# A change to a kernel

A Trainium2 kernel in raw Bass. Each change is traced through the code before it is run; then its result is given, and at the end why.

## The inputs

From the reference program:

~~~python
D_MODEL = 2048
BATCH = 1
SEQ = 256
DEPTH = 1
CHUNK = 64
HEAD_DIM = 64
N_HEADS_SWA = 16
N_KV_SWA = 4
N_HEADS_FOX = 16
WINDOW = 128
WINDOW_CHUNKS = WINDOW // CHUNK
Q_BLOCK = 128
ROPE_THETA = 10000.0
D_FF = 5632
CONV_W = 3
EPS = 1e-5
NEG_INF = -1e30
MIX_WIDTH = (N_HEADS_SWA + N_HEADS_FOX) * HEAD_DIM
SWA_Q = N_HEADS_SWA * HEAD_DIM
SWA_KV = N_KV_SWA * HEAD_DIM
FOX_W = N_HEADS_FOX * HEAD_DIM
IN_SPLITS = (SWA_Q, SWA_KV, SWA_KV, FOX_W, FOX_W, FOX_W, N_HEADS_FOX)
IN_WIDTH = SWA_Q + 2 * SWA_KV + 3 * FOX_W + N_HEADS_FOX
kernel_name = "hymba_swa_sink_fox_convffn"
_drawn_inputs = setup_inputs
def setup_inputs(seed: int = 0) -> dict:
    key = jax.random.key(seed)
    ks = jax.random.split(key, 14)
    f32 = jnp.float32
    x = jax.random.normal(ks[0], (BATCH, SEQ, D_MODEL), f32)
    norm_mix = 1.0 + 0.02 * jax.random.normal(ks[1], (DEPTH, D_MODEL), f32)
    w_in = jax.random.normal(ks[2], (DEPTH, D_MODEL, IN_WIDTH), f32) * D_MODEL ** -0.5
    sinks = 0.5 * jax.random.normal(ks[3], (DEPTH, N_HEADS_SWA), f32)
    b_f = jax.random.uniform(ks[4], (DEPTH, N_HEADS_FOX), f32, 1.0, 5.0)
    w_o = jax.random.normal(ks[5], (DEPTH, MIX_WIDTH, D_MODEL), f32) * MIX_WIDTH ** -0.5
    norm_ffn = 1.0 + 0.02 * jax.random.normal(ks[6], (DEPTH, D_MODEL), f32)
    w_up = jax.random.normal(ks[7], (DEPTH, D_MODEL, 2 * D_FF), f32) * D_MODEL ** -0.5
    conv_w = jax.random.normal(ks[8], (DEPTH, CONV_W, 2 * D_FF), f32) * CONV_W ** -0.5
    conv_b = 0.01 * jax.random.normal(ks[9], (DEPTH, 2 * D_FF), f32)
    w_down = jax.random.normal(ks[10], (DEPTH, D_FF, D_MODEL), f32) * D_FF ** -0.5
    norm_final = 1.0 + 0.02 * jax.random.normal(ks[11], (D_MODEL,), f32)
    return {"x": x, "norm_mix": norm_mix, "w_in": w_in, "sinks": sinks, "b_f": b_f,
            "w_o": w_o, "norm_ffn": norm_ffn, "w_up": w_up, "conv_w": conv_w,
            "conv_b": conv_b, "w_down": w_down, "norm_final": norm_final}
def setup_inputs(seed=0):
    import zlib
    import numpy as np
    out = dict(_drawn_inputs(seed))
    spreads = {}
    factors = {'norm_mix': 5.78, 'sinks': 8.0, 'norm_ffn': 3.85, 'conv_b': 8.0, 'norm_final': 2.909}
    for name, (base, spread) in spreads.items():
        noise = np.random.default_rng([zlib.crc32(name.encode()), seed]).standard_normal(out[name].shape)
        drawn = base * np.exp(spread * noise) if base else spread * noise
        out[name] = __import__('jax').numpy.asarray(drawn.astype(out[name].dtype))
    for name, factor in factors.items():
        out[name] = (out[name] * factor).astype(out[name].dtype)
    return out
~~~

## The kernel

This version passes the check below. Parts that the changes do not touch are left out, as marked.

~~~python
import numpy as np
import concourse.bass as bass
from concourse import mybir
from contextlib import ExitStack
F32 = mybir.dt.float32
R32 = mybir.dt.float32r
ALU = mybir.AluOpType
ACT = mybir.ActivationFunctionType
AX = mybir.AxisListType
P = 128
D = 2048
S = 256
KB = D // P
MT = S // P
HD = 64
# ... lines 16 to 20 left out
QSCALE = HD ** -0.5
# ... lines 22 to 34 left out
GROUPS = D // 512
DOWN_TILES = FB // 2
T_QUAD = 8
QUAD_TILES = 16
VALUE_TILES = tuple(range(12, 16))
T_WO = T_QUAD + QUADS * QUAD_TILES
PAIRS = KB // 2
# ... lines 42 to 48 stand in the diff
SUMS_AFTER = ((9, 10, 11, 13, 14, 15, 17, 18, 19, 20), (4, 5, 7, 8, 9, 10, 12, 13, 14, 15))
EXTRA = 2
COMBINE = {0: (0,), 1: (1, 2), 2: (3,), 3: (4,)}
A11, A21, A12, A22 = (0, 0), (0, 1), (1, 0), (1, 1)
S2, S4, S3, S1 = range(4)
def down_plan():
# ... lines 55 to 61 left out
DOWN = down_plan()
DOWN_END = len(DOWN)
T_END = T_DOWN + DOWN_END
# ... lines 65 to 111 left out
class Steps:
    def __init__(self, eng, sem):
        self.eng, self.sem, self.base, self.k, self.i, self.per = eng, sem, 0, 0, 0, 0
# ... lines 115 to 120 left out
    def done(self, ins):
        ins.then_inc(self.sem, 1)
        self.k += 1
    def wait(self):
        self.eng.wait_ge(self.sem, self.i * self.per + (self.base + self.k))
# ... lines 126 to 134 left out
def program(nc, x, norm_mix, w_in, sinks, b_f, w_o, norm_ffn, w_up, conv_w, conv_b, w_down, norm_final,
            ident_c, tri_c, mask_b_c, cos_c, sin_c, out):
    ctx = ExitStack()
    with ctx:
# ... lines 139 to 142 left out
        def sem(name):
            return ctx.enter_context(nc.semaphore(name))
# ... lines 145 to 147 left out
        nat = sb("nat", [P, MT, D])
# ... lines 149 to 210 left out
        gfin = sb("gfin", [P, D])
# ... lines 212 to 223 left out
        z_gain = sb("z_gain", [P, MT, 512])
# ... lines 225 to 227 left out
        pj = ps("pj", [P, 4, 512])
# ... lines 229 to 236 left out
        p5, p6, p7, p8 = tr_ps[:, 1], pj[:, 0], pj[:, 1], pj[:, 3]
        d_w = [sem(f"d_w{i}") for i in range(RING + EXTRA)]
        t_done = [sem(f"t_done{i}") for i in range(2)]
        tsum_s = sem("tsum_s")
        d_x = [sem(f"d_x{i}") for i in range(4)]
        d_id, d_nrm, d_cnv, d_cst, d_tab, d_gf, d_out = (sem(n) for n in (
            "d_id", "d_nrm", "d_cnv", "d_cst", "d_tab", "d_gf", "d_out"))
        hi_done, lo_done, mm_done = sem("hi_done"), sem("lo_done"), sem("mm_done")
        hi_part, lo_part = sem("hi_part"), sem("lo_part")
        act_step, dve_step, pool_step = sem("act_step"), sem("dve_step"), sem("pool_step")
        cst_t, cst_c = sem("cst_t"), sem("cst_c")
        x_t, xhi, xlo = sem("x_t"), sem("xhi"), sem("xlo")
        d_bias = sem("d_bias")
        vf_s, trig_s = sem("vf_s"), sem("trig_s")
        half_s, kq_s, evac_d, evac_a = sem("half_s"), sem("kq_s"), sem("evac_d"), sem("evac_a")
        ones_s = sem("ones_s")
        rms1_root, rms1_done, diag_done, rms1_ps, r1b_done = (sem(n) for n in (
            "rms1_root", "rms1_done", "diag_done", "rms1_ps", "r1b_done"))
        f_abs, f_ln, nlf_s, fcum_ps, fcum_s, nft_ps, nft_s, nft_out, bias_s = (sem(n) for n in (
            "f_abs", "f_ln", "nlf_s", "fcum_ps", "fcum_s", "nft_ps", "nft_s", "nft_out",
            "bias_s"))
        tri_s, kta_s, swap_s, krope_s, nsink_s, quad_s, fq_s = (sem(n) for n in (
            "tri_s", "kta_s", "swap_s", "krope_s", "nsink_s", "quad_s", "fq_s"))
        va_s, never_s, sa_s, sf_s, maxa_s, expa_s, read_s, negmax_s, exp_s, proba_s, prob_s = (sem(n) for n in (
            "va_s", "never_s", "sa_s", "sf_s", "maxa_s", "expa_s", "read_s", "negmax_s", "exp_s", "proba_s", "prob_s"))
        pt_s, d_pa, d_pf, pv_s, mixhi_s, mixlo_s = (sem(n) for n in ("pt_s", "d_pa", "d_pf", "pv_s", "mixhi_s", "mixlo_s"))
        y_s, yturn_s, yhi_s, ylo_s, ysq_s, y2_tot, y2_root, r2_s, r2_out, d_r2 = (sem(n) for n in (
            "y_s", "yturn_s", "yhi_s", "ylo_s", "ysq_s", "y2_tot", "y2_root", "r2_s", "r2_out", "d_r2"))
        d_y = [sem(f"d_y{i}") for i in range(2)]
        pad_s, moved_s, moved_d, u_s, c0_s, conv_s, silu_s, gated_s, ghi_s, glo_s = (sem(n) for n in (
            "pad_s", "moved_s", "moved_d", "u_s", "c0_s", "conv_s", "silu_s", "gated_s", "ghi_s", "glo_s"))
        s_fp, shi_s, slo_s, first_s, comb_s = (sem(n) for n in (
# ... lines 269 to 274 stand in the diff
        r2_dram = nc.dram_tensor("r2_dram", (MT, SIDE, BLOCK), F32).ap()
        win = w_in[0].rearrange("(t c p) n -> t p c n", p=P, c=4)
        wo = w_o[0].rearrange("(t c p) n -> t p c n", p=P, c=2)
        wup = w_up[0].rearrange("(t c p) n -> t p c n", p=P, c=2)
        wdn = w_down[0].rearrange("(t c p) n -> t p c n", p=P, c=2)
        def narrow(t, slot):
            return t[:, slot, 0:TILE].rearrange("p (c n) -> p c n", c=4)
# ... lines 282 to 292 left out
        rows = flat[:, D:D + 5 * P].rearrange("p (j n) -> p j n", j=5)
# ... lines 294 to 305 left out
        ss3 = small[:, 8:16].rearrange("p (m g) -> p m g", m=2)
        part3 = small[:, 16:18]
        root3 = small[:, 18:20]
        r3 = small[:, 20:22]
# ... lines 310 to 320 left out
        def _(sp):
            def load_x(c):
                for m in range(MT):
                    sp.dma_start(nat[:, m, c * 512:(c + 1) * 512],
                                 x[0, m * P:(m + 1) * P, c * 512:(c + 1) * 512]).then_inc(d_x[c], 16)
            def load(t, slot, dst, src):
                sp.wait_ge(lo_done, t - (RING - 1))
                sp.dma_start(dst, src).then_inc(d_w[slot], 16)
            def blocks_out(part, q, landed):
                c0, n = quarters[part]
                sp.wait_ge(pt_s, q * 3 + (part + 1))
                for a in range(SIDE):
                    sp.dma_start(flat[:, c0 + a * n * BLOCK:c0 + (a + 1) * n * BLOCK],
                                 prob_t[a * BLOCK:(a + 1) * BLOCK, c0:c0 + n * P].rearrange("p (b x) -> p b x", b=SIDE)).then_inc(landed, 16)
# ... lines 335 to 344 left out
            for kt in range(4):
                va_slot, ka_slot = 2 * kt % RING, (2 * kt + 1) % RING
                if kt == 0:
                    load_x(0)
                    sp.dma_start(rows[0:KB, 0], norm_mix.rearrange("a (b p) -> (a b) p", p=P)).then_inc(d_nrm, 16)
                if 2 * kt >= RING:
                    sp.wait_ge(lo_done, 2 * kt - (RING - 1))
                sp.dma_start(with_gates(raw, va_slot)[:, :, 0:256], win[kt][:, :, COL_VA:COL_VA + 256]).then_inc(d_w[va_slot], 16)
                sp.dma_start(with_gates(raw, va_slot)[:, :, 256:VA_COLS], win[kt][:, :, COL_F:COL_F + NH]).then_inc(d_w[va_slot], 16)
                if 2 * kt >= RING:
                    sp.wait_ge(lo_done, 2 * kt + 1 - (RING - 1))
                sp.dma_start(narrow(raw, ka_slot), win[kt][:, :, COL_KA:COL_KA + 256]).then_inc(d_w[ka_slot], 16)
                if kt < 3:
                    load_x(kt + 1)
            for dst, src in ((cos_t[:], cos_c), (sin_t[:], sin_c), (tri_f[:], tri_c), (mask_b[:], mask_b_c)):
                sp.dma_start(dst, src).then_inc(d_tab, 16)
            def quad(j, attend):
                for n, col in enumerate((COL_QA, COL_KF, COL_QF, COL_VF)):
                    load_unit(j, n, j * 256 + col, attend)
                    if n == 2:
                        sp.wait_ge(nft_out, 16)
                        sp.wait_ge(fcum_s, 1)
                        sp.wait_ge(trig_s, 2)
                        sp.dma_start(key_bias[:, bass.ds(j * 4, 4), P:384],
                                     nft_dram[bass.ds(j * 4, 4)].partition_broadcast(P)).then_inc(d_bias, 16)
            quad(0, False)
            with sp.Fori(1, QUADS) as j:
                quad(j, True)
            def y_out(s):
                if s in WO_LAST:
                    n = WO_LAST.index(s)
                    sp.wait_ge(yturn_s, n + 1)
                    for a in range(SIDE):
                        c0 = n % 2 * 1024 + a * 256
                        sp.dma_start(flat[:, c0:c0 + 256],
# ... lines 380 to 393 left out
            with sp.Fori(1, UP_PAIRS) as j:
                up_loads(j, False)
            for t, (g, kind, part, kt) in enumerate(DOWN):
                if t < RING:
                    sp.wait_ge(lo_done, T_DOWN + t - (RING - 1))
                elif raw_before(t):
                    sp.wait_ge(lo_done, T_DOWN + raw_before(t)[-1] + 1)
                else:
                    sp.wait_ge(glo_s, UP_PAIRS)
                dst = down_raw(t)[:, 0:TILE]
                if kind == "plain" or part == 0:
                    sp.dma_start(dst.rearrange("p (c n) -> p c n", c=2),
                                 wdn[kt][:, :, (2 * g + part) * 512:(2 * g + part + 1) * 512]).then_inc(d_w[raw_slot(t)], 16)
                elif part == 1:
                    sp.dma_start(dst[:, 512:TILE], wdn[kt][:, 1, (2 * g + 1) * 512:(2 * g + 2) * 512]).then_inc(d_w[raw_slot(t)], 16)
                else:
                    j = sums_index(t - part)
# ... lines 411 to 423 stand in the diff
        @block.gpsimd
        def _(pool):
            pool.memset(ones[:], 1.0).then_inc(ones_s, 1)
            pool.wait_ge(d_x[1], 32)
            for j in range(3):
                pool.dma_start(rows[0:2 * FB, 1 + j], conv_w[0, j].rearrange("(b p) -> b p", p=P)).then_inc(d_cnv, 16)
# ... lines 430 to 437 left out
            def one_at_a_time(turn, step, i):
                if 5 * turn + step > 0:
                    pool.wait_ge(t_done[i], 16 * (5 * turn + step))
                pool.wait_ge(mm_done, turn_tile(turn, 2 * step + i))
# ... lines 442 to 447 left out
            def weight_sums(turn):
# ... lines 449 to 458 left out
                for i in range(2):
# ... lines 460 to 462 left out
                    pool.dma_start(t13_dram[j].rearrange("p (c n) -> p c n", c=2), w[:, :, right],
                                   accum_op=ALU.add).then_inc(t_done[i], 16)
                for i in range(2):
                    j = 2 * turn + i
                    one_at_a_time(turn, 3, i)
                    pool.dma_start(t42_dram[j, :, 512:TILE], t13_dram[j, :, 0:512], accum_op=ALU.add).then_inc(t_done[i], 16)
                for i in range(2):
                    j = 2 * turn + i
                    one_at_a_time(turn, 4, i)
                    pool.dma_start(t42_dram[j, :, 0:512], t42_dram[j, :, 512:TILE], accum_op=ALU.add).then_inc(t_done[i], 16)
# ... lines 473 to 493 left out
            pool.wait_ge(z_s, 8)
            pool.dma_start(gfin[:], norm_final.partition_broadcast(P)).then_inc(d_gf, 16)
        @block.scalar
        def _(act):
            act.dma_start(ident[:], ident_c).then_inc(d_id, 16)
            act.dma_start(rows[KB:2 * KB, 0], norm_ffn.rearrange("a (b p) -> (a b) p", p=P)).then_inc(d_nrm, 16)
            st = Steps(act, act_step)
            def split_hi(t, slot, paired=False):
                act.wait_ge(d_w[slot], (t - slot) * (16 // RING) + (48 if slot % 2 == 0 else 16))
                act.wait_ge(mm_done, t - (RING - 1))
                if paired:
                    ins = act.activation(side_by_side(slot)[:, :, 0], narrow(raw, slot), ACT.Copy)
                else:
                    ins = act.activation(hi[:, slot, 0:TILE], raw[:, slot, 0:TILE], ACT.Copy)
                ins.then_inc(hi_done, 1)
            def split_hi_early(t):
                slot, n = t % RING, SLOT if t % 2 == 0 else TILE
                act.wait_ge(d_w[slot], (t // RING + 1) * (32 if t % 2 == 0 else 16))
                if t >= RING:
                    act.wait_ge(mm_done, t - (RING - 1))
                act.activation(hi[:, slot, 0:n], raw[:, slot, 0:n], ACT.Copy).then_inc(hi_done, 1)
            def split_hi_part(t, c):
                act.wait_ge(d_w[t], 32)
                ins = act.activation(with_gates(hi, t)[:, c], with_gates(raw, t)[:, c], ACT.Copy)
                ins.then_inc(hi_done if c == 3 else hi_part, 1)
            def input_hi(c):
                act.wait_ge(x_t, c // 2 + 1)
                act.activation(act_hi[:, c], x_banks[c][:, 0:S], ACT.Copy, scale=g1[:, c:c + 1]).then_inc(xhi, 1)
            def square(m):
                for c in range(4):
                    act.wait_ge(d_x[c], 32)
                if m > 0:
                    st.wait()
                st.done(act.activation(flat[:, 0:D], nat[:, m, :], ACT.Square, accum_out=ss1[:, m:m + 1]))
            act.wait_ge(cst_t, 1)
            act.activation(cst[:, 0:2 * KB], pj[:, 3, 0:2 * KB], ACT.Copy).then_inc(cst_c, 1)
# ... lines 530 to 557 left out
            def cross_half(pair, dst):
                act.activation(dst[:], pj[:, 2 * pair:2 * pair + 2, S:2 * S], ACT.Copy).then_inc(half_s, 1)
            def values():
                act.activation(vf[:, 0], pj[:, 2, S:2 * S], ACT.Copy, scale=r1c[:, 0:1])
                act.activation(vf[:, 1], pj[:, 3, S:2 * S], ACT.Copy, scale=r1c[:, 1:2]).then_inc(evac_a, 1)
            act.wait_ge(pad_s, 1)
            st.wait()
            act.activation(root1, ss1, ACT.Sqrt, bias=eps, scale=1.0 / D).then_inc(rms1_root, 1)
            split_hi(T_QUAD, 0)
            act.wait_ge(rms1_done, 1)
            act.wait_ge(mm_done, T_QUAD - 1)
# ... lines 569 to 575 left out
            st.wait()
            act.activation(fg[:, 3], fg[:, 2], ACT.Ln, bias=1.0).then_inc(f_ln, 1)
            act.wait_ge(mm_done, T_QUAD)
            cross_half(1, rope_a)
            act.wait_ge(rms1_ps, 1)
            act.activation(r1b[:], sc_ps[:, 0, 0:S], ACT.Copy).then_inc(r1b_done, 1)
            def attention(s, q):
                if s == SOFTMAX:
                    act.wait_ge(maxa_s, q + 1)
                    for i in range(8):
                        act.activation(prob_a[:, i], sc_a[:, i], ACT.Exp, bias=stat_a[:, 0, i:i + 1],
                                       accum_out=stat_a[:, 1, i:i + 1])
                    act.activation(stat_a[:, 3], stat_a[:, 2], ACT.Exp).then_inc(expa_s, 1)
                if s in ACT_EXP:
                    p = ACT_EXP[s]
                    act.wait_ge(negmax_s, q * 2 + (p + 1))
                    for t, (c0, c1) in enumerate(((0, 128), (128, 384))):
                        for h in range(2):
                            pr = prob_f[:, p, h, c0:c1]
                            ins = act.activation(pr, pr, ACT.Exp, bias=stat_f[:, p, 0, 2 * t + h:2 * t + h + 1],
                                                 accum_out=stat_f[:, p, 1, 2 * t + h:2 * t + h + 1])
                    ins.then_inc(exp_s, 1)
                if s == EVACUATE:
                    for n, chunk in enumerate((0, 8)):
                        act.wait_ge(pv_s, q * 2 + (n + 1))
                        act.activation(mix_hi[:, bass.ds(q * 2 + chunk, 2), :].rearrange("p a n -> p (a n)"), tr_ps[:, n],
                                       ACT.Copy).then_inc(mixhi_s, 1)
            def quad(j, attend):
                for s in range(QUAD_TILES):
                    if s in (8, 12):
                        act.wait_ge(mm_done, j * QUAD_TILES + (T_QUAD + s))
# ... lines 607 to 613 left out
                    if s == 4:
                        act.wait_ge(mm_done, j * QUAD_TILES + (T_QUAD + 4))
# ... lines 616 to 625 left out
                    elif s == 2:
                        act.wait_ge(krope_s, 1)
                        for h in range(2):
                            for e in range(2):
                                act.activation(kta[h * 64:h * 64 + 64, e::2, :], qa[e * 64:e * 64 + 64],
                                               ACT.Copy).then_inc(kta_s, 1)
                    elif s == 1:
                        act.wait_ge(nft_ps, 1)
                        act.activation(nft[:].rearrange("p (m b i) -> p m i b", m=MT, b=SIDE),
                                       sc_ps[0:NH, 1, 0:S].rearrange("p (m i b) -> p m i b", m=MT, b=SIDE),
                                       ACT.Copy).then_inc(nft_s, 1)
                        act.wait_ge(fcum_ps, 1)
                        act.activation(fcum[:].rearrange("p a n -> p (a n)"), tr_ps[:, 0, 0:MT * NH], ACT.Copy,
                                       scale=-1.0).then_inc(fcum_s, 1)
                        act.wait_ge(evac_a, 1)
                        act.activation(va[0:64, 1], va[64:128, 0], ACT.Copy).then_inc(va_s, 1)
                        act.activation(va[64:128, 1], va[0:64, 2], ACT.Copy).then_inc(va_s, 1)
                        act.wait_ge(cst_t, 2)
                        act.activation(cst[:, 2 * KB:384], tr_ps[:, 1, 128:480], ACT.Copy).then_inc(cst_c, 1)
# ... lines 645 to 647 left out
                    if s == 15:
                        act.wait_ge(mm_done, j * QUAD_TILES + (T_QUAD + 16))
# ... lines 650 to 653 left out
            def y_squares(n):
                if n > 0:
                    act.wait_ge(ysq_s, MT * n)
                for m in range(MT):
                    act.wait_ge(y_s, 2 * n + m + 1)
                    act.activation(ysq[:, m], nat[:, m, n * 512:(n + 1) * 512], ACT.Square,
                                   accum_out=ss2[:, m, n:n + 1]).then_inc(ysq_s, 1)
            def y_hi_turned(n):
                act.wait_ge(d_y[n % 2], (n // 2 + 1) * PARTS_Y)
                for b in range(4):
                    k = 4 * n + b
                    act.activation(act_hi[:, k].rearrange("p (a x) -> p a x", a=SIDE), y_turned[n % 2][:, b], ACT.Copy, scale=g2[:, k:k + 1]).then_inc(yhi_s, 1)
# ... lines 666 to 672 left out
            def root_of_squares(s):
                if s == 1:
                    act.wait_ge(y2_tot, 1)
                    act.activation(root2, tot2, ACT.Sqrt, bias=eps, scale=1.0 / D).then_inc(y2_root, 1)
# ... lines 677 to 683 left out
            def move_blocks(j, v, first, last, tiles_done):
                act.wait_ge(mm_done, tiles_done)
                if not (isinstance(j, int) and 2 * j + v == 0):
                    act.wait_ge(u_s, step_of(j, v, 2, 0))
                for i in range(first, last):
                    a, b = divmod(i, SIDE)
                    rows = up_banks[v][a * BLOCK:(a + 1) * BLOCK].rearrange("p m (w b i) -> p m w b i", w=4, b=SIDE)[:, :, :, b]
                    ins = act.activation(moved[b * BLOCK:(b + 1) * BLOCK, :, a % 2, a // 2::2].rearrange("p w m i -> p m w i"), rows, ACT.Copy)
                return ins
            def conv_first(j, v, pair):
# ... lines 694 to 696 left out
                for w in range(2 * pair, 2 * pair + 2):
                    act.activation(conv_o[:, v, w], ub[:, w, 2:S + 2], ACT.Identity, scale=tap(2, j * 4 + (w + v * FB)),
# ... lines 699 to 703 left out
            def gated_hi(j):
                act.wait_ge(gated_s, j + 1)
                act.activation(g_hi[:, bass.ds(j * 4, 4), :].rearrange("p a n -> p (a n)"),
                               conv_o[:, 1].rearrange("p w n -> p (w n)"), ACT.Copy).then_inc(ghi_s, 1)
# ... lines 708 to 714 left out
            def up_step(j, v, first):
                for s in range(UP_TILES):
# ... lines 717 to 721 left out
                    elif not first:
# ... lines 723 to 734 left out
            def squares(n):
                if n > 0:
                    act.wait_ge(zsq_s, n)
                for m in range(MT):
                    act.wait_ge(z_s, 2 * n + (m + 5))
                    ins = act.activation(z_gain[:, m], nat[:, m, n * 512:(n + 1) * 512], ACT.Square,
                                         accum_out=ss3[:, m, n:n + 1])
                ins.then_inc(zsq_s, 1)
            def down_hi(t):
                slot = t % RING
                g, kind, part, kt = DOWN[t]
                c0 = 512 if kind == "sums" and part == 1 else 0
                act.wait_ge(d_w[raw_slot(t)], slot_loads(t))
                act.wait_ge(mm_done, T_DOWN + t - (RING - 1))
                act.activation(hi[:, slot, c0:TILE], down_raw(t)[:, c0:TILE], ACT.Copy).then_inc(hi_done, 1)
            def sums_hi(q):
                act.wait_ge(s_fp, 4 * q + 4)
                act.activation(s_hi[:, q], sums[:, 0:384], ACT.Copy)
                act.activation(g_hi[:, 2 * SUM_KT[q], P:2 * P], sums[:, 384:512], ACT.Copy).then_inc(shi_s, 1)
            last_step = (UP_PAIRS - 1, 1)
            half = SIDE * SIDE // 2
            for t in range(DOWN_END):
                if t == 6:
                    act.activation(small[:, 24:25], eps, ACT.Sqrt)
                if t + LEAD < DOWN_END:
# ... lines 760 to 772 left out
                for g in range(2):
                    if t == SUMS_END[g]:
                        act.wait_ge(mm_done, T_DOWN + SUMS_END[g])
                        if g == 0:
                            act.wait_ge(slo_s, len(SUM_KT))
                        act.activation(sums_of[g], p1, ACT.Copy).then_inc(first_s, 1)
                if t == SUMS_END[1]:
                    squares(0)
                if t == SUMS_END[1] + 1:
                    squares(1)
                if t == SUMS_END[1] + 3:
# ... lines 784 to 799 stand in the diff
            def split_lo(t, slot, paired=False):
                dve.wait_ge(hi_done, t + 1)
                if paired:
                    both = side_by_side(slot)
                    dve.tensor_tensor(both[:, :, 1], narrow(raw, slot), both[:, :, 0].bitcast(F32),
                                      ALU.subtract).then_inc(lo_done, 1)
# ... lines 806 to 817 left out
            def input_lo(c):
                dve.wait_ge(xhi, c + 1)
                dve.scalar_tensor_tensor(act_lo[:, c], x_banks[c][:, 0:S], g1[:, c:c + 1],
                                         act_hi[:, c].bitcast(F32), ALU.mult, ALU.subtract).then_inc(xlo, 1)
            dve.memset(small[:, 92:93], 0.0).then_inc(z_s, 4)
# ... lines 823 to 840 left out
            dve.tensor_scalar(nsink[:], nsink[:], -1.0, None, ALU.mult).then_inc(nsink_s, 1)
# ... lines 842 to 849 left out
            for m in range(MT):
                dve.tensor_scalar(diag[:, m], ident[:], r1c[:, m:m + 1], None, ALU.mult).then_inc(diag_done, 1)
            dve.wait_ge(d_tab, 64)
            dve.tensor_copy(tri[:], tri_f[:]).then_inc(tri_s, 1)
            def join_halves(pair, dst, n):
                dve.wait_ge(half_s, n)
                dve.tensor_tensor(dst[:], dst[:], pj[:, 2 * pair:2 * pair + 2, 0:S], ALU.add).then_inc(evac_d, 1)
                dve.wait_ge(evac_d, n)
            def rope(dst, scale):
                st.done(dve.scalar_tensor_tensor(rope_a[:], rope_a[:], scale,
                                                 cos_r[:].unsqueeze(1).broadcast_to([P, 2, S]), ALU.mult, ALU.mult))
                st.done(dve.tensor_tensor(swap[:], swap[:], sin_r[:].unsqueeze(1).broadcast_to([P, 2, S]), ALU.mult))
                st.wait()
                return dve.tensor_tensor(dst[:], rope_a[:], swap[:], ALU.add)
            split_lo(T_QUAD, 0)
            dve.wait_ge(evac_a, 1)
            for m in range(MT):
                st.done(dve.scalar_tensor_tensor(fg[:, 0, m], pj[:, m, 256:VA_COLS], r1c[:, m:m + 1],
                                                 bf_b[:], ALU.mult, ALU.add))
            st.wait()
            dve.scalar_tensor_tensor(fg[:, 1], fg[:, 0], -1.0, fg[:, 0], ALU.mult, ALU.max).then_inc(f_abs, 1)
            st.done(dve.tensor_scalar(fg[:, 4], fg[:, 0], 0.0, None, ALU.min))
# ... lines 872 to 874 left out
            st.wait()
            st.done(dve.tensor_tensor(fg[:, 5], fg[:, 3], fg[:, 4], ALU.subtract))
            st.wait()
# ... lines 878 to 882 left out
            dve.tensor_tensor(cos_r[:], cos_t[:], r1b[:], ALU.mult).then_inc(trig_s, 1)
            dve.tensor_tensor(sin_r[:], sin_t[:], r1b[:], ALU.mult).then_inc(trig_s, 1)
            dve.wait_ge(trig_s, 2)
            def turn_quarters(part):
                c0, n = quarters[part]
                rows = flat[:, c0:c0 + n * P].rearrange("p (k b i) -> p b k i", k=n, b=SIDE)
                cols = prob_t[:, c0:c0 + n * P].rearrange("p (b k i) -> p b k i", k=n, b=SIDE)
                dve.transpose(cols, rows).then_inc(pt_s, 1)
            def attention(s, q):
                if s == SOFTMAX:
# ... lines 893 to 895 left out
                    st.done(dve.tensor_reduce(stat_a[:, 0], sc_a, AX.X, ALU.max, negate=True))
                    st.wait()
                    st.done(dve.tensor_tensor(stat_a[:, 0], stat_a[:, 0], nsv, ALU.min))
                    st.wait()
# ... lines 900 to 916 left out
                if s == DVE_NORM_A:
                    dve.wait_ge(expa_s, q + 1)
                    st.done(dve.tensor_tensor(stat_a[:, 1], stat_a[:, 1], stat_a[:, 3], ALU.add))
                    st.wait()
                    st.done(dve.reciprocal(stat_a[:, 4], stat_a[:, 1]))
                    st.wait()
                    dve.tensor_tensor(prob_a, prob_a, stat_a[:, 4].unsqueeze(2).broadcast_to([P, 8, P]),
                                      ALU.mult).then_inc(proba_s, 1)
# ... lines 925 to 932 left out
                if s in DVE_NORM:
# ... lines 934 to 936 left out
                    st.wait()
# ... lines 938 to 952 left out
            def quad(j, attend):
                for s in range(QUAD_TILES):
                    if s in (8, 12):
                        pair, dst, scale = (1, kf, 1.0) if s == 8 else (0, qf, QSCALE)
                        join_halves(pair, dst, j * 3 + (3 if s == 8 else 4))
                        dve.scalar_tensor_tensor(dst[:], dst[:], scale, r1b[:].unsqueeze(1).broadcast_to([P, 2, S]), ALU.mult,
                                                 ALU.mult).then_inc(kq_s, 1)
# ... lines 960 to 977 left out
                    if s == BIAS:
# ... lines 979 to 982 left out
                        dve.tensor_tensor(kb[:, :, 2 * P:384], kb[:, :, 2 * P:384], mask, ALU.add).then_inc(bias_s, 1)
# ... lines 984 to 1034 left out
            def scale_rows():
                st.wait()
                for pair in range(2):
                    rows = ub[:, 2 * pair:2 * pair + 2, 2:S + 2]
                    dve.tensor_tensor(rows, rows, r2b[:].unsqueeze(1).broadcast_to([P, 2, S]), ALU.mult).then_inc(u_s, 1)
            def conv_rest(j, v, pair):
# ... lines 1041 to 1044 left out
                st.wait()
                for w in range(2 * pair, 2 * pair + 2):
                    dve.scalar_tensor_tensor(conv_o[:, v, w], ub[:, w, 0:S], tap(0, j * 4 + (w + v * FB)),
                                             conv_o[:, v, w], ALU.mult, ALU.add).then_inc(conv_s, 1)
            def gate(j):
                dve.wait_ge(silu_s, j + 1)
                dve.wait_ge(conv_s, j * 8 + 8)
                dve.tensor_tensor(conv_o[:, 1], conv_o[:, 0], conv_o[:, 1], ALU.mult).then_inc(gated_s, 1)
# ... lines 1053 to 1092 left out
            def down_lo(t):
                slot = t % RING
                g, kind, part, kt = DOWN[t]
                c0 = 512 if kind == "sums" and part == 1 else 0
# ... lines 1097 to 1099 left out
            def add_values(q):
# ... lines 1101 to 1105 left out
                dve.tensor_tensor(whole[:], g_hi[:, blocks].rearrange("p b n -> p (b n)").bitcast(F32),
                                  g_lo[:, blocks].rearrange("p b n -> p (b n)").bitcast(F32), ALU.add).then_inc(s_fp, 1)
# ... lines 1108 to 1114 left out
                dve.tensor_tensor(sums[:, 0:P], sums[:, 2 * P:3 * P], whole[:, 3 * P:4 * P], ALU.add).then_inc(s_fp, 1)
# ... lines 1116 to 1122 left out
            def combine(g, step):
                whole, sums = wholes[g], sums_of[g]
                c11, c21, c12, c22 = [nat[:, m, (2 * g + n) * 512:(2 * g + n + 1) * 512] for n in range(2) for m in range(2)]
                if step == 0:
                    dve.wait_ge(mm_done, T_DOWN + SUMS_END[g])
                    dve.tensor_tensor(c11, p2, c11, ALU.add).then_inc(comb_s, 1)
                    dve.tensor_tensor(c21, p4, c21, ALU.add).then_inc(comb_s, 1)
# ... lines 1130 to 1135 left out
                if step == 1:
                    dve.wait_ge(comb_s, 8 * g + 1)
                    dve.tensor_tensor(c11, c11, sums[:], ALU.add).then_inc(z_s, 1)
                    dve.wait_ge(comb_s, 8 * g + 3)
                    dve.wait_ge(z_s, 4 * g + 5)
                    dve.tensor_tensor(sums[:], whole[:], p7, ALU.subtract).then_inc(comb_s, 1)
                if step == 2:
                    dve.tensor_tensor(c12, c12, whole[:], ALU.add).then_inc(comb_s, 1)
                    dve.wait_ge(comb_s, 8 * g + 4)
                    dve.tensor_tensor(c21, c21, sums[:], ALU.subtract).then_inc(z_s, 1)
                if step == 3:
                    dve.wait_ge(comb_s, 8 * g + 4)
                    dve.tensor_tensor(c22, c22, sums[:], ALU.add).then_inc(comb_s, 1)
                    dve.wait_ge(comb_s, 8 * g + 5)
                    dve.tensor_tensor(c12, p5, c12, ALU.add).then_inc(comb_s, 1)
                if step == 4:
                    dve.wait_ge(comb_s, 8 * g + 6)
                    dve.tensor_tensor(c22, p5, c22, ALU.add).then_inc(comb_s, 1)
            def make_z(n, m):
                cols = nat[:, m, n * 512:(n + 1) * 512]
                dve.tensor_tensor(cols, (p3, p8)[m], cols, ALU.add).then_inc(z_s, 1)
            def gain(n):
                dve.wait_ge(zsq_s, n + 1)
                for m in range(MT):
                    ins = dve.tensor_tensor(nat[:, m, n * 512:(n + 1) * 512], nat[:, m, n * 512:(n + 1) * 512],
                                            gfin[:, n * 512:(n + 1) * 512], ALU.mult)
# ... lines 1162 to 1168 left out
            dve.wait_ge(mm_done, T_DOWN)
            for t in range(DOWN_END):
# ... lines 1171 to 1178 left out
                if t + LEAD < DOWN_END:
# ... lines 1180 to 1193 left out
                if t == GROUP_END[0]:
                    dve.wait_ge(mm_done, T_DOWN + GROUP_END[0])
                    dve.wait_ge(comb_s, 8)
                    for m in range(MT):
                        make_z(1, m)
# ... lines 1199 to 1201 left out
                if t == SUMS_END[1] + 5:
                    gain(1)
                if t == SUMS_END[1] + 6:
                    gain(2)
                if t == SUMS_END[1] + 7:
                    dve.tensor_reduce(small[:, 26:28], ss3[:, :, 0:3], AX.X, ALU.add).then_inc(z_tot, 1)
# ... lines 1208 to 1226 stand in the diff
            def warm(count):
                for n in range(count):
                    pe.matmul(pj[:, 2, 0:P], ones[:], ones[:], start=True, stop=True)
            warm(WARM)
            pe.wait_ge(d_id, 16)
            def turn_x_pair(pr):
                pe.wait_ge(d_x[pr // 2], 32)
                for c in (2 * pr, 2 * pr + 1):
                    if c >= 4:
                        pe.wait_ge(xlo, c - 3)
                    for m in range(MT):
                        ins = pe.transpose(x_banks[c][:, m * P:(m + 1) * P], nat[:, m, c * P:(c + 1) * P], ident[:])
# ... lines 1239 to 1254 left out
            def features(t, slot, pair, kt, first):
# ... lines 1256 to 1266 left out
                ins.then_inc(mm_done, 1)
            def tokens(t, slot, kt, first, scores_ready):
# ... lines 1269 to 1282 left out
                ins.then_inc(mm_done, 1)
            def values_and_gates(kt):
# ... lines 1285 to 1299 left out
                ins.then_inc(mm_done, 1)
# ... lines 1301 to 1323 left out
            def scores_a():
                for g, chunks, keys in ((0, (0, 3), (0, 128)), (1, (1, 2), (0, 64))):
                    for p in range(2):
                        for c in range(2):
                            for h in range(2):
                                half, c0 = slice(h * HD, (h + 1) * HD), g * 256 + p * P
                                n = 64 if chunks[c] == 0 else P
                                dst = sc_ps[c * 64:c * 64 + 64, h, c0:c0 + P].rearrange("q (b i) -> q i b", b=SIDE)
# ... lines 1332 to 1425 left out
            for s, (n, pair) in enumerate(WO_ORDER):
# ... lines 1427 to 1449 left out
                ins.then_inc(mm_done, 1)
                attention(s + NEXT, QUADS - 1)
            def up_step(j, v, first):
                if not first:
                    pe.wait_ge(moved_s, step_of(j, v, 1, -1))
                elif v == 1:
                    pe.wait_ge(y_s, MT * GROUPS)
                for s in range(UP_TILES):
# ... lines 1458 to 1470 left out
                    ins.then_inc(mm_done, 1)
# ... lines 1472 to 1479 left out
            def down_plain(t):
                g, kind, half, kt = DOWN[t]
                wh, wl = wide(hi, t % RING), wide(lo, t % RING)
                banks = ((p2, p4), (p3, p8))[half]
# ... lines 1484 to 1494 left out
            def down(t, tiles):
                g, kind, half, kt = DOWN[t]
                for c in range(2):
                    for m in tiles:
                        b, cols = 2 * kt + c, slice(m * P, (m + 1) * P)
                        bank = ((p2, p4), (p3, p8))[half][m]
# ... lines 1501 to 1503 left out
            def down_sums(t):
# ... lines 1505 to 1518 left out
                elif part == 1:
                    hi2(p3, *s_part(S4), wh[:, 1], start=q == 0)
                elif part == 2:
# ... lines 1522 to 1530 left out
                elif part == 1:
                    ins = lo1(p3, s_part(S4)[0], wl[:, 1])
                elif part == 2:
# ... lines 1534 to 1539 left out
            for t in range(DOWN_END - LAST):
# ... lines 1541 to 1545 left out
                if DOWN[t][1:3] == ("sums", 0) and kt == SUM_KT[0]:
# ... lines 1547 to 1549 left out
                    else:
                        pe.wait_ge(comb_s, 8)
                        pe.wait_ge(z_s, 8)
                if g == 0 and kind == "sums" and part == 1:
                    pe.wait_ge(slo_s, SUM_KT.index(kt) + 1)
                if kind == "plain":
                    ins = down_plain(t)
                else:
                    ins = down_sums(t)
                ins.then_inc(mm_done, 1)
            for m in range(MT):
# ... lines 1561 to 1566 stand in the diff
    pos = np.arange(S)
    inv = (1.0 / (np.float32(10000.0) ** (np.arange(HD // 2, dtype=np.float32) * np.float32(2.0 / HD)))).astype(np.float32)
    ang = (pos.astype(np.float32)[None, :] * inv[:, None]).astype(np.float32)
    cos, sin = np.cos(ang).astype(np.float32), np.sin(ang).astype(np.float32)
    tri = np.triu(np.ones((P, P), np.float32))
    q, k = np.arange(P)[:, None], np.arange(S)[None, :]
    def mask(valid):
        both = np.concatenate([valid(q, k[:, :P]), valid(q + P, k)], axis=1)
# ... lines 1575 to 1583 left out
def kernel(**inputs):
# ... lines 1585 to 1591 left out
    result = nc.dram_tensor("result", (1, S, D), F32, kind="ExternalOutput").ap()
    program(nc, *args, result)
    return run_bass_kernel_spmd(nc, [arrays], core_ids=[0]).results[0]["result"]
~~~

## The check

Each version is built for the chip and then run in the instruction-level simulator with its race detector on. The run must end, and the outputs must be finite and agree with the reference within bounds. A version can fail by a data race, a semaphore race, a deadlock, NaN or inf, wrong values, a read of memory that it has not written, or a refusal by the build. The simulator fills memory that was never written with NaN and refuses most reads of bytes that still belong to an earlier tile. The race detector takes semaphore waits and drains, with what follows from them, as order. Queue order serves between TensorE's matmuls and transposes, except in the row-tile case below; on another engine it does not order a compute instruction's write after an earlier compute instruction's read, whatever the distance. It also counts as data races, when nothing orders them, two engines on one PSUM bank and 32-partition quadrant, reads included; two matmuls from different row tiles of one tiling mode into one bank and quadrant; and two Pool instructions in which different Q7 cores both read or both write the same 16 partitions, the cores being counted from each operand's start partition. A wait on an engine's compute instruction covers its earlier compute instructions. Most reads of SBUF or PSUM bytes last written under another tensor's name are refused, padding included.

## Change 1, to the kernel above

~~~diff
--- before.py
+++ after.py
@@ -42,7 +42,7 @@
 T_UP = T_WO + GROUPS * PAIRS
 UP_TILES = 8
 T_DOWN = T_UP + UP_PAIRS * 2 * UP_TILES
-OUT_CUTS = (0, 512, 1024, 1536, D)
+OUT_CUTS = (0, 448, 896, 1536, D)
 LAST = RING
 SUM_KT = tuple(range(4, 14))
 PLAIN_KT = tuple(kt for kt in range(DOWN_TILES) if kt not in SUM_KT)
@@ -269,6 +269,7 @@
             "s_fp", "shi_s", "slo_s", "first_s", "comb_s"))
         z_s, zsq_s, z_tot, z_root, z_rms, fin_a, fin_d, part_s, last_s = (sem(n) for n in (
             "z_s", "zsq_s", "z_tot", "z_root", "z_rms", "fin_a", "fin_d", "part_s", "last_s"))
+        seeded_s = sem("seeded_s")
         t13_dram = nc.dram_tensor("t13_dram", (TSUMS, P, TILE), F32).ap()
         t42_dram = nc.dram_tensor("t42_dram", (TSUMS, P, TILE), F32).ap()
         nft_dram = nc.dram_tensor("nft_dram", (NH, S), F32).ap()
@@ -411,13 +412,13 @@
                     sp.wait_ge(tsum_s, j + 1)
                     sp.dma_start(dst, (t13_dram, t42_dram)[part - 2][j]).then_inc(d_w[raw_slot(t)], 16)
             for m in range(MT):
-                for k in (1, 0, 2, 3):
-                    if k == 0 and m == 1:
+                for k in (2, 0, 1, 3):
+                    if k == 1 and m == 1:
                         continue
-                    if k == 0:
-                        sp.wait_ge(fin_a, 1)
+                    if k < 2:
+                        sp.wait_ge(fin_a, 2 * m + k + 1)
                     else:
-                        sp.wait_ge(fin_d, 3 * m + k)
+                        sp.wait_ge(fin_d, 2 * m + k - 1)
                     cols = slice(OUT_CUTS[k], OUT_CUTS[k + 1])
                     sp.dma_start(out[0, m * P:(m + 1) * P, cols], nat[:, m, cols]).then_inc(d_out, 16)
             sp.wait_ge(d_out, 128)
@@ -784,16 +785,20 @@
                     squares(2)
             act.wait_ge(part_s, 1)
             for m in range(MT):
-                act.wait_ge(z_s, 2 * 3 + m + 5)
-                act.activation(gfin[:, m * 512:(m + 1) * 512], nat[:, m, 3 * 512:D], ACT.Square, accum_out=ss3[:, m, 3:4]).then_inc(zsq_s, 1)
+                if m == 0:
+                    act.wait_ge(z_s, 2 * 3 + 5)
+                else:
+                    act.wait_ge(last_s, 2)
+                z = (nat[:, 0, 3 * 512:D], p8)[m]
+                act.activation(gfin[:, m * 512:(m + 1) * 512], z, ACT.Square, accum_out=ss3[:, m, 3:4]).then_inc(zsq_s, 1)
                 act.wait_ge(zsq_s, 4 + m)
                 act.activation(root3[:, m:m + 1], ss3[:, m, 3:4], ACT.Sqrt, bias=part3[:, m:m + 1],
                                scale=1.0 / D).then_inc(z_root, 1)
                 act.wait_ge(z_rms, m + 4)
-                act.activation(nat[:, m, 0:OUT_CUTS[1]], nat[:, m, 0:OUT_CUTS[1]], ACT.Copy,
-                               scale=r3[:, m:m + 1]).then_inc(fin_a, 1)
-            act.wait_ge(fin_a, 2)
-            act.dma_start(out[0, P:2 * P, 0:OUT_CUTS[1]], nat[:, 1, 0:OUT_CUTS[1]]).then_inc(d_out, 16)
+                for c0, c1 in zip(OUT_CUTS[0:2], OUT_CUTS[1:3]):
+                    act.activation(nat[:, m, c0:c1], nat[:, m, c0:c1], ACT.Copy, scale=r3[:, m:m + 1]).then_inc(fin_a, 1)
+            act.wait_ge(fin_a, 4)
+            act.dma_start(out[0, P:2 * P, OUT_CUTS[1]:OUT_CUTS[2]], nat[:, 1, OUT_CUTS[1]:OUT_CUTS[2]]).then_inc(d_out, 16)
         @block.vector
         def _(dve):
             st = Steps(dve, dve_step)
@@ -1208,19 +1213,25 @@
                     dve.wait_ge(z_tot, 1)
                     dve.tensor_scalar(part3, small[:, 26:28], 1.0 / D, EPS, ALU.mult, ALU.add).then_inc(part_s, 1)
             dve.wait_ge(comb_s, 16)
+            dve.wait_ge(mm_done, T_END - LAST)
+            dve.tensor_tensor(p8, p8, nat[:, 1, 3 * 512:D], ALU.add).then_inc(seeded_s, 1)
+            c0, c1 = OUT_CUTS[2:4]
             for m in range(MT):
-                dve.wait_ge(last_s, m + 1)
-                make_z(3, m)
-                dve.wait_ge(z_s, 2 * 3 + m + 5)
-                st.done(dve.tensor_tensor(z_gain[:, m], nat[:, m, 3 * 512:D], gfin[:, 3 * 512:D], ALU.mult))
+                if m == 0:
+                    dve.wait_ge(last_s, 1)
+                    make_z(3, 0)
+                    dve.wait_ge(z_s, 2 * 3 + 5)
+                    st.done(dve.tensor_tensor(z_gain[:, 0], nat[:, 0, 3 * 512:D], gfin[:, 3 * 512:D], ALU.mult))
                 dve.wait_ge(z_root, m + 1)
                 dve.reciprocal(r3[:, m:m + 1], root3[:, m:m + 1]).then_inc(z_rms, 1)
                 dve.wait_ge(z_rms, m + 4)
-                st.wait()
-                for c0, c1 in zip(OUT_CUTS[1:3], OUT_CUTS[2:4]):
-                    dve.tensor_scalar(nat[:, m, c0:c1], nat[:, m, c0:c1], r3[:, m:m + 1], None, ALU.mult).then_inc(fin_d, 1)
+                dve.tensor_scalar(nat[:, m, c0:c1], nat[:, m, c0:c1], r3[:, m:m + 1], None, ALU.mult).then_inc(fin_d, 1)
                 dve.wait_ge(zsq_s, 4 + m)
-                dve.tensor_scalar(nat[:, m, 3 * 512:D], z_gain[:, m], r3[:, m:m + 1], None, ALU.mult).then_inc(fin_d, 1)
+                if m == 0:
+                    st.wait()
+                    dve.tensor_scalar(nat[:, 0, c1:D], z_gain[:, 0], r3[:, 0:1], None, ALU.mult).then_inc(fin_d, 1)
+                else:
+                    dve.scalar_tensor_tensor(nat[:, 1, c1:D], p8, r3[:, 1:2], gfin[:, c1:D], ALU.mult, ALU.mult).then_inc(fin_d, 1)
         @block.tensor
         def _(pe):
             pe.wait_ge(ones_s, 1)
@@ -1561,6 +1572,8 @@
                 for t in range(DOWN_END - LAST, DOWN_END):
                     if m == 0:
                         pe.wait_ge(lo_done, T_DOWN + t + 1)
+                    elif t == DOWN_END - LAST:
+                        pe.wait_ge(seeded_s, 1)
                     ins = down(t, [m])
                 ins.then_inc(last_s, 1)
 def constants():
~~~

### Trace

1. The diff, hunk by hunk.
- `OUT_CUTS` becomes (0, 448, 896, 1536, 2048).
- A new semaphore `seeded_s` is made.
- SP: output order is k = 2, 0, 1, 3, with new `fin_a` and `fin_d` thresholds, and k = 1 of m = 1 is skipped.
- ACT: for m = 1 the Square reads `p8` after `last_s` 2. ACT scales two column ranges per m and issues the last DMA for columns 448:896.
- DVE: it adds `nat[:, 1, 1536:D]` into `p8`, drops `make_z(3, 1)`, scales one range 896:1536, and finishes m = 1 with a `scalar_tensor_tensor` from `p8`.
- PE: the first tile of the m = 1 pass waits for `seeded_s` 1.

2. How long is the last stretch? `split_hi` waits for `(t - slot) * (16 // RING) + 48` on even slots. With RING = 4, slot 0 receives two DMAs at t = 0 and two at t = 4, which is 64, then one at t = 8, giving 80. The formula gives 8·4 + 48 = 80, so RING and LAST are 4.

3. Is `p8` already an open, started accumulation when DVE seeds it? `PLAIN_KT` has 22 − 10 = 12 members. Half 1 goes to `(p3, p8)`, and `p3` also holds the S4 product of the sums. The code also uses t = SUMS_END[1] + 7, so at least eight tiles follow there, more than LAST. The body of `down_plan` and the start flags are left out. However, `down(t, [m])` covers only the last four tiles, and the earlier half-1 tiles went through `down_plain`, so the start belongs to one of those.

4. Does a matmul add onto a DVE write? The Trainium skill's PSUM page says VectorE writes neither set nor clear the written bits, and that a matmul without the first flag adds where the bit is set. It warns that a nonzero seed is lost where an earlier first flag left the bit clear. Here the earlier half-1 tiles have written all 512 columns of `p8` in every quadrant, after the start, so the bits are set. The added value is the old partial sum plus c22, and four more tiles accumulate on it. The final `p8` equals what `make_z(3, 1)` formed, with the additions in another order.

5. Order of that seed. `dve.wait_ge(mm_done, T_END - LAST)`: PE increments once per tile in `range(DOWN_END - LAST)`, so the count T_DOWN + DOWN_END − 4 = T_END − 4 is reached exactly when those tiles have completed. PE then runs m = 0 on `(p3, p8)[0] = p3`, another bank. For m = 1 at t = DOWN_END − 4 it waits for `seeded_s` 1. PE and DVE never meet in `p8`.

6. Is c22 complete before the seed reads it? In group g, the `comb_s` values implied by the waits are 3 after step 0, 4 in step 1, 5 in step 2, 6 and 7 in step 3, and 8 after step 4's `c22`. `dve.wait_ge(comb_s, 16)` therefore covers `c22` of group 1, which is `nat[:, 1, 1536:2048]`.

7. Could the new waits form a cycle? DVE's wait needs matmuls fed by `lo_done`, and all of DVE's splits are issued before this point. PE's m = 0 pass needs only `lo_done`. The seed depends on neither `last_s` nor ACT. Then ACT m = 0 needs `z_s` 11, DVE needs `z_root` 1, ACT needs `z_rms` 4; for m = 1 ACT needs `last_s` 2, DVE needs `z_root` 2, ACT needs `z_rms` 5. The chain advances without a loop.

8. `z_s` after one `make_z` has gone: 4 from the memset, 2 from steps 1 and 2 of group 0, 2 from `make_z(1, m)`, giving 8. Group 1's two give 10, and `make_z(3, 0)` gives 11 = 2·3 + 5. `squares(2)` asks at most 10. No printed wait still asks for 12.

9. Do ACT and DVE collide on `p8` at the end? ACT's Square reads it after `last_s` 2 and increments `zsq_s` to 5 (three `squares`, then m = 0 and m = 1). DVE waits for `zsq_s` 4 + 1 = 5 before its `scalar_tensor_tensor`. Through ACT, that wait also orders DVE after PE's last matmul. The reads are serial.

10. Operand rules: the seed has one PSUM input, one SBUF input and an fp32 PSUM output. The final instruction has `p8` as its only PSUM tensor, `gfin` from SBUF and `r3[:, 1:2]` as pointer scalar. The skill limits VectorE to one PSUM tensor input, which both obey.

11. Was the removed `st.wait()` needed before the 896:1536 scaling? Those bytes come from `gain(1)` and `gain(2)` on DVE. `dve.wait_ge(z_rms, m + 4)` waits on a reciprocal issued after them, and a wait on an engine's compute instruction covers its earlier compute instructions. For m = 0, `z_gain[:, 0]` is still guarded by `st.wait()` before its reader. For m = 1, that same `z_rms` wait (5) covers the seed's read of `nat[:, 1, 1536:D]` before it is overwritten.

12. ACT now rewrites columns 512:896, which `gain(1)` writes. ACT waits for `part_s`, issued after the gains, and again for `z_rms`. The ranges 448:896 and 896:1536 do not overlap. ACT's Squares overwrite `gfin` columns 0:512 and 512:1024, while DVE still needs only 1536:2048; the gains that read the lower columns precede `part_s`.

13. Output counts. `fin_a` per m is 2: SP asks 1, 2 for m = 0 and 3 for m = 1; ACT asks 4. `fin_d` per m is 2: k = 2 asks 1 then 3, k = 3 asks 2 then 4, matching the order middle range, then 1536:D. DMAs: 4 + 3 on SP and 1 on ACT make 8·16 = 128, as `d_out` requires. The eight pieces tile both row blocks.

14. Weighing: no printed line leaves an access unordered, and no wait is out of reach. The riskiest access is the DVE add into an open accumulation in `p8`; the `mm_done` wait before it and PE's `seeded_s` wait after it close its order, and the bits set by earlier half-1 tiles preserve the value. What remains is the unseen start flags and plan. The forecast is a pass.

Verdict before the run: it passes the check (chance of passing: 90 in 100).

### Result

The version passed the check. It also gave the right result on a Trainium2 chip.

## Why change 1 passed

A near version failed with a data race:

~~~text
PsumBankConflict: PSUM bank conflict (core 0): Activation READ(pj) and the earlier DVE READ(pj) both use PSUM bank 3, partitions 0-31, and nothing orders them: the earlier instruction is DVE instruction #1023 and engine Activation is only synchronized with DVE instructions through #1019.
Prior Instruction I-4168 : DVE TensorTensor wait:S[last_s]>=2 out=[dt.float32@z_gain_104_set+512:[[1024, 128], [1, 512]]] in=[dt.float32@pj_set+1536:[[2048, 128], [1, 512]], dt.float32@gfin_98_set+1536:[[2048, 128], [1, 512]]] op=AluOpType.mult  update:S[dve_step]++1
[cut]
~~~

From that version to this one (the hunks that bear on the fault; 3 others are left out):

~~~diff
--- before.py
+++ after.py
@@ -1216,19 +1216,21 @@
             dve.wait_ge(mm_done, T_END - LAST)
             dve.tensor_tensor(p8, p8, nat[:, 1, 3 * 512:D], ALU.add).then_inc(seeded_s, 1)
+            c0, c1 = OUT_CUTS[2:4]
             for m in range(MT):
-                dve.wait_ge(last_s, m + 1)
                 if m == 0:
+                    dve.wait_ge(last_s, 1)
                     make_z(3, 0)
                     dve.wait_ge(z_s, 2 * 3 + 5)
-                z = (nat[:, 0, 3 * 512:D], p8)[m]
-                st.done(dve.tensor_tensor(z_gain[:, m], z, gfin[:, 3 * 512:D], ALU.mult))
+                    st.done(dve.tensor_tensor(z_gain[:, 0], nat[:, 0, 3 * 512:D], gfin[:, 3 * 512:D], ALU.mult))
                 dve.wait_ge(z_root, m + 1)
                 dve.reciprocal(r3[:, m:m + 1], root3[:, m:m + 1]).then_inc(z_rms, 1)
                 dve.wait_ge(z_rms, m + 4)
-                st.wait()
-                for c0, c1 in zip(OUT_CUTS[1:3], OUT_CUTS[2:4]):
-                    dve.tensor_scalar(nat[:, m, c0:c1], nat[:, m, c0:c1], r3[:, m:m + 1], None, ALU.mult).then_inc(fin_d, 1)
+                dve.tensor_scalar(nat[:, m, c0:c1], nat[:, m, c0:c1], r3[:, m:m + 1], None, ALU.mult).then_inc(fin_d, 1)
                 dve.wait_ge(zsq_s, 4 + m)
-                dve.tensor_scalar(nat[:, m, 3 * 512:D], z_gain[:, m], r3[:, m:m + 1], None, ALU.mult).then_inc(fin_d, 1)
+                if m == 0:
+                    st.wait()
+                    dve.tensor_scalar(nat[:, 0, c1:D], z_gain[:, 0], r3[:, 0:1], None, ALU.mult).then_inc(fin_d, 1)
+                else:
+                    dve.scalar_tensor_tensor(nat[:, 1, c1:D], p8, r3[:, 1:2], gfin[:, c1:D], ALU.mult, ALU.mult).then_inc(fin_d, 1)
         @block.tensor
         def _(pe):
~~~

The easiest place to break is `p8`, PSUM bank 3: the m = 1 Square on ACT and a DVE instruction both read it once the last matmul is done. In the near version DVE ran `dve.wait_ge(last_s, m + 1)` and then `tensor_tensor(z_gain[:, m], z, gfin...)` with `z` equal to `p8`. ACT's Square, as printed in change 1, waits for `last_s` 2 as well; the near version's ACT lines are not shown. Both started from the same signal and neither waited for the other.

The message names that DVE instruction: `wait:S[last_s]>=2`, inputs `pj_set+1536` and `gfin_98_set+1536`, output `z_gain_104_set+512`. The ACT read of `pj` is likely the Square; the cut text does not show it. The deciding rule is in the check and on the Trainium skill's PSUM page: two engines may not be on one bank and quadrant at once, reads included.

Here that DVE product is gone. After the last matmul DVE reads `p8` only in the closing `scalar_tensor_tensor`, after `dve.wait_ge(zsq_s, 4 + m)`, which is 5 for m = 1. The three `squares` calls and the two tail Squares make 5, so ACT's read has finished. DVE's earlier seed is held from PE by `mm_done` before it and `seeded_s` after it, and the add survives because earlier matmuls set the bits.

The trace in hindsight. The forecast was right, and step 9 decided it: it pairs ACT's Square with DVE's last read and recounts `zsq_s` to 5, the place where the near version raced. A statement in step 7 is false. Step 7 says "The seed depends on neither `last_s` nor ACT"; its `mm_done` wait needs splits that start with ACT's `down_hi`, and `comb_s` 16 rests on sums ACT copies out. Those ACT instructions precede ACT's tail, so there is still no cycle. Steps 3 and 4 inferred the start flags from left-out code; the right result, on the chip too, settles that the seed was kept.

To carry over. When a change lets two engines read a matmul result straight from PSUM instead of an SBUF copy, check that one reader waits for the other's completion: a shared wait on the matmul does not order two reads of one bank and quadrant.
